# A change to a kernel

A Trainium2 kernel in Tile. Each change is traced through the code before it is run; then its result is given, and at the end why.

## The inputs

From the reference program:

~~~python
D_MODEL = 1024
BATCH = 1
SEQ = 1024
DEPTH = 1
CHUNK = 64
Q_BLOCK = 128
CONV_WIDTH = D_MODEL // 2
CONV_K = 3
DA_HEADS = 4
DA_HEAD_DIM = 64
DA_V_DIM = 2 * DA_HEAD_DIM
DA_QK_WIDTH = 2 * DA_HEADS * DA_HEAD_DIM
DA_V_WIDTH = DA_HEADS * DA_V_DIM
D_FF = 2816
ROPE_THETA = 10000.0
NORM_EPS = 1e-6
LAMBDA_STD = 0.1
IN_SPLITS = [CONV_WIDTH, CONV_WIDTH, CONV_WIDTH, DA_QK_WIDTH, DA_QK_WIDTH, DA_V_WIDTH, D_MODEL, D_MODEL]
IN_WIDTH = sum(IN_SPLITS)
kernel_name = "hybrid_conv_diffattn_macaron_block"
_drawn_inputs = setup_inputs
def setup_inputs(seed: int = 0) -> dict:
    key = jax.random.key(seed)
    ks = jax.random.split(key, 24)
    f32 = jnp.float32
    def w(k, shape, fan_in):
        return jax.random.normal(k, shape, f32) * (fan_in ** -0.5)
    def gain(k, shape):
        return 1.0 + 0.02 * jax.random.normal(k, shape, f32)
    L = DEPTH
    return {
        "x": jax.random.normal(ks[0], (BATCH, SEQ, D_MODEL), f32),
        "norm_ffn1": gain(ks[1], (L, D_MODEL)),
        "ffn1_gate": w(ks[2], (L, D_MODEL, D_FF), D_MODEL),
        "ffn1_up": w(ks[3], (L, D_MODEL, D_FF), D_MODEL),
        "ffn1_down": w(ks[4], (L, D_FF, D_MODEL), D_FF),
        "norm_mix": gain(ks[5], (L, D_MODEL)),
        "w_in": w(ks[6], (L, D_MODEL, IN_WIDTH), D_MODEL),
        "b_gate": 0.01 * jax.random.normal(ks[7], (L, 2 * D_MODEL), f32),
        "conv_w": w(ks[8], (L, CONV_K, CONV_WIDTH), CONV_K),
        "w_conv_out": w(ks[9], (L, CONV_WIDTH, D_MODEL), CONV_WIDTH),
        "lambda_q1": LAMBDA_STD * jax.random.normal(ks[10], (L, DA_HEAD_DIM), f32),
        "lambda_k1": LAMBDA_STD * jax.random.normal(ks[11], (L, DA_HEAD_DIM), f32),
        "lambda_q2": LAMBDA_STD * jax.random.normal(ks[12], (L, DA_HEAD_DIM), f32),
        "lambda_k2": LAMBDA_STD * jax.random.normal(ks[13], (L, DA_HEAD_DIM), f32),
        "subln_g": gain(ks[14], (L, DA_V_DIM)),
        "w_attn_out": w(ks[15], (L, DA_V_WIDTH, D_MODEL), DA_V_WIDTH),
        "w_o": w(ks[16], (L, D_MODEL, D_MODEL), D_MODEL),
        "norm_ffn2": gain(ks[17], (L, D_MODEL)),
        "ffn2_gate": w(ks[18], (L, D_MODEL, D_FF), D_MODEL),
        "ffn2_up": w(ks[19], (L, D_MODEL, D_FF), D_MODEL),
        "ffn2_down": w(ks[20], (L, D_FF, D_MODEL), D_FF),
        "norm_final": gain(ks[21], (D_MODEL,)),
    }
def setup_inputs(seed=0):
    import zlib
    import numpy as np
    out = dict(_drawn_inputs(seed))
    spreads = {}
    factors = {'norm_ffn1': 4.77,
     'b_gate': 26.346,
     'lambda_q1': 200.0,
     'subln_g': 41.768,
     'norm_ffn2': 21.657,
     'norm_final': 20.915,
     'lambda_q2': 43.28,
     'lambda_k2': 8.0}
    for name, (base, spread) in spreads.items():
        noise = np.random.default_rng([zlib.crc32(name.encode()), seed]).standard_normal(out[name].shape)
        drawn = base * np.exp(spread * noise) if base else spread * noise
        out[name] = __import__('jax').numpy.asarray(drawn.astype(out[name].dtype))
    for name, factor in factors.items():
        out[name] = (out[name] * factor).astype(out[name].dtype)
    return out
~~~

## The kernel

This version passes the check below. Parts that the changes do not touch are left out, as marked.

~~~python
import math
from collections import deque
from contextlib import ExitStack
import numpy as np
import concourse.bass as bass
import concourse.tile as tile
from concourse import mybir
from concourse._compat import with_exitstack
from concourse.masks import make_identity
F32 = mybir.dt.float32
F32R = mybir.dt.float32r
AF = mybir.ActivationFunctionType
ALU = mybir.AluOpType
AX = mybir.AxisListType
P = 128
SEQ = 1024
TH = 512
D = 1024
DFF = 2816
NFP = DFF // 256
NWP = 20
EPS = 1e-6
HEADS = 4
LAM_INIT = 0.8 - 0.6 * math.exp(-0.3 * 0)
NEG_BIG = -1.5e38
C_G1, C_GM, C_G2, C_GF = 0, 8, 16, 24
C_BG = 32
# ... lines 28 to 65 stand in the diff
        self.left[i] = deque()
        def first():
            self.left[i].extend(self.tiles(i))
        self.left[i].append(None)
        def step():
            l = self.left[i]
            if not l:
                return
            if l[0] is None:
# ... lines 75 to 83 stand in the diff
        l = self.left[i]
        if l and l[0] is None:
            l.popleft()
            l.extend(self.tiles(i))
# ... lines 88 to 95 stand in the diff
    PL = 0.75
    add_pool = 0.75
    lo_pool = 0.25
    b_lo_pool = 0.25
    b_hi_act = 0.85
    def __init__(self, ctx, tc, io):
        self.tc = tc
        self.nc = tc.nc
        self.io = io
        self.n = 0
        ep = lambda **kw: ctx.enter_context(tc.tile_pool(**kw))
        self.sb = ep(name="sb", bufs=1)
        self.psum = ep(name="psum", bufs=1, space=bass.MemoryType.PSUM)
        self.dram = ep(name="dram", bufs=1, space=bass.MemoryType.DRAM)
        self.acc = {}
        self.queue = deque()
        self.bg = deque()
        self.rot = self.na = 0
        self.halves = deque()
    def t(self, tag, shape, dtype=F32, bufs=None):
        self.n += 1
        return self.sb.tile(shape, dtype, tag=tag, name=f"{tag}_{self.n}", bufs=bufs or self.BUFS.get(tag, 1))
    def C(self, dtype=F32):
        return self.t("C", [P, TH], dtype)
    PS_BUFS = {"ps": 1, "sc": 2, "ot": 1, "at": 2}
    def ps(self, tag="ps"):
        self.n += 1
        w = SEQ if tag == "sc" else TH
        return self.psum.tile([P, w], F32, tag=tag, name=f"{tag}_{self.n}", bufs=self.PS_BUFS[tag])
    def psd(self):
        kind = ("sc", "at", "sc", "ps", "half", "ot", "half", "at")[self.rot % 8]
        self.rot += 1
        if kind == "half":
            return self.halves.popleft()
        r = self.ps(kind)
        if kind == "sc":
            self.halves.append(r[:, TH:])
            return r[:, :TH]
        return r
    def dt(self, name, shape):
        return self.dram.tile(shape, F32, tag=name, name=name)
    def submit(self, prep, run):
        self.queue.append((run, prep()))
        if len(self.queue) > self.AHEAD:
            self.step()
    def step(self):
        run, a = self.queue.popleft()
        run(a)
    def flush(self):
        while self.queue:
            self.step()
        self.rot, self.halves = 0, deque()
    def background(self, n=None):
        for _ in range(min(len(self.bg), n or self.BG)):
            self.bg.popleft()()
    def share(self, key, frac):
        a = self.acc.get(key, 0.0) + frac
        hit = a >= 1.0 - 1e-9
        self.acc[key] = a - 1.0 if hit else a
        return hit
    def tt(self, out, a, b, op, pool=0.0, key="tt"):
        e = self.nc.gpsimd if self.share(key, pool) else self.nc.vector
        e.tensor_tensor(out, a, b, op)
    def split(self, src, hi, lo, hi_act=1.0, lo_pool=0.0, key="s"):
        if self.share(key + "h", hi_act):
            self.nc.scalar.copy(hi, src)
# ... lines 162 to 177 stand in the diff
        mm = lambda *x, **kw: self.nc.tensor.matmul(*x, skip_group_check=True, **kw)
        for k in range(nk):
            mm(ps, a[:, 0, k], hi[:, k], start=first and k == 0, stop=False)
            mm(ps, a[:, 0, k], lo[:, k], start=False, stop=False)
            mm(ps, a[:, 1, k], hi[:, k], start=False, stop=k == nk - 1)
    def load_raw(self, src):
# ... lines 184 to 195 stand in the diff
                    bank[CHAIN[i]] = self.psd()
                ps = bank[CHAIN[i]]
                self.mm3(ps, a, b, 4, i in HEADS_OF)
                if n + 1 < len(ORDER):
# ... lines 200 to 205 stand in the diff
                else:
                    nc.vector.tensor_tensor(C[o, t], C[o, t], ps, ALU.add)
                if LAST[o, t] == i:
                    done(o, t, C[o, t])
            return prep, run
        return [job(n, i) for n, i in enumerate(ORDER)]
    def plain_jobs(self, raws, B, dones):
        made, acc = {}, {}
        def job(x, o, t, n, kk):
            def prep():
                if t == 0:
                    self.na += 1
                    a = made[x, o, kk] = self.t("AF"[self.na % 2], [P, 2, 4, P], F32R)
                    self.split(raws[x][:, o, 4 * kk : 4 * kk + 4, :], a[:, 0], a[:, 1], 1.0, self.PL, "pa")
                return made[x, o, kk]
            def run(a):
                hi, lo = B.get(PLAIN[kk, t])
                if n == 0:
                    acc[x, o, t] = self.psd()
                ps = acc[x, o, t]
                mm = self.nc.tensor.matmul
                for q in range(4):
                    mm(ps, a[:, 0, q], hi[:, q], start=n == q == 0, stop=False)
                    mm(ps, a[:, 0, q], lo[:, q], start=False, stop=False)
                    mm(ps, a[:, 1, q], hi[:, q], start=False, stop=n == 1 and q == 3)
                self.background()
                if n == 1:
                    c = self.C()
                    self.nc.scalar.copy(c, ps)
# ... lines 235 to 272 stand in the diff
            return
        a = st[t][0]
        if st[t][1] == 1:
            self.nc.vector.scalar_tensor_tensor(a, a, D * EPS / P, sq, ALU.add, ALU.add)
        else:
            self.tt(a, a, sq, ALU.add, pool, "st")
        st[t][1] += 1
    def rstd(self, ps, n, width):
        nc = self.nc
        y = self.C()[:, :width]
        v = self.C()[:, :width]
        nc.scalar.activation(y, ps, AF.Abs_reciprocal_sqrt, scale=1.0 / n)
        nc.vector.scalar_tensor_tensor(v, ps, 0.5 / n, y, ALU.mult, ALU.mult)
        nc.vector.tensor_tensor(v, v, y, ALU.mult)
        nc.vector.scalar_tensor_tensor(v, v, -1.5, y, ALU.add, ALU.mult)
        return v
    def rstd_light(self, ps, n):
        nc = self.nc
        y, v, a = self.C(), self.C(), self.C()
        nc.scalar.activation(y, ps, AF.Abs_reciprocal_sqrt, bias=self.eps, scale=1.0 / n)
        nc.vector.tensor_scalar(v, ps, 0.5 / n, 0.5 * EPS, ALU.mult, ALU.add)
        nc.scalar.activation(a, y, AF.Square)
        nc.gpsimd.tensor_tensor(v, a, v, ALU.mult)
        nc.vector.scalar_tensor_tensor(a, v, -1.5, y, ALU.add, ALU.mult)
        return a
    def setup(self):
        nc = self.nc
        self.cst = self.t("cst", [P, C_N])
        nc.sync.dma_start(self.cst, self.io["consts"])
# ... lines 302 to 306 left out
        nc.vector.tensor_scalar(self.ng, self.cst[:, 0:32], -1.0, None, ALU.mult)
    def ffn_loads(self, wg, wu):
        return [self.load_raw(wg[0]), self.load_raw(wu[0])]
    def ffn_in(self, raws, B, wg, wu, gd, j0=0):
        nc = self.nc
        for j in range(j0, NFP):
            rg, ru = raws
            G = {}
# ... lines 315 to 357 stand in the diff
            for o in range(2):
                h[o][t] = self.t("Q", [P, 4, TH])
                self.nc.sync.dma_start(h[o][t], src[o][t])
        return h
class Finish:
    ST = 0.75
    APPLY = 0.35
    def __init__(self, k, gcol, spill):
        self.k, self.gcol, self.spill = k, gcol, spill
        self.h = None
        self.st, self.cnt = {}, {0: 0, 1: 0}
        self.B = Blocks(k, 4)
    def __call__(self, o, t, j):
        k, nc = self.k, self.k.nc
        src = self.h[o][t][:, j, :]
        sq = k.C()
        nc.scalar.activation(sq, src, AF.Square)
        k.add_square(self.st, t, sq, self.ST)
        if self.B.q[o][t] is None:
            self.B.q[o][t] = k.t("Q", [P, 4, TH])
        c = self.gcol + 4 * o + j
        nc.scalar.activation(self.B.q[o][t][:, j, :], src, AF.Copy, scale=k.ng[:, c : c + 1])
        if self.spill is not None and j == 3:
            nc.sync.dma_start(self.spill[o][t], self.h[o][t])
        self.cnt[t] += 1
        if self.cnt[t] == 8:
            k.bg.append(lambda: self.scale(t))
            for a in range(2):
                for b in range(4):
                    k.bg.append(lambda a=a, b=b: self.apply(t, a, b))
            self.after(t)
    def scale(self, t):
        k = self.k
        ps = k.psd()
        with k.tc.high_priority(offset=k.HP):
            k.nc.tensor.matmul(ps, k.ones, self.st[t][0], start=True, stop=True)
            self.r = k.rstd(ps, D, TH)
    def apply(self, t, a, b):
        u = self.B.q[a][t][:, b, :]
# ... lines 397 to 403 stand in the diff
        nc = k.nc
        self.k, self.gd = k, gd
        self.h = [[None, None], [None, None]]
        raws = [k.t("Q", [P, 2, 8, P]) for _ in range(2)]
        self.st, self.r, self.s, self.A, self.acc, self.G = {}, {}, {}, {}, {}, {}
        self.B = Blocks(k, 4)
        self.B.q = self.h
        dma = nc.sync.dma_start
        for kk in range(2):
            q = slice(4 * kk, 4 * kk + 4)
            h = self.h[kk][0] = k.t("Q", [P, 4, TH])
            dma(h[:, 0:2], x[kk][0][:, 0:2])
            dma(raws[0][:, 0, q], wg[:, 0, q])
            dma(h[:, 2:4], x[kk][0][:, 2:4])
            dma(raws[0][:, 1, q], wg[:, 1, q])
            for o in range(2):
                dma(raws[1][:, o, q], wu[:, o, q])
            self.s[kk, 0] = k.t("Q", [P, 4, TH], F32R), k.t("Q", [P, 4, TH], F32R)
        for kk in range(2):
            self.h[kk][1] = k.t("Q", [P, 4, TH])
            dma(self.h[kk][1], x[kk][1])
            self.s[kk, 1] = k.t("Q", [P, 4, TH], F32R), k.t("Q", [P, 4, TH], F32R)
        self.raws = raws
# ... lines 427 to 430 left out
    def operand(self, o, t, js):
        nc = self.k.nc
        hi, lo = self.s[o, t]
        for j in js:
            src = self.h[o][t][:, j]
            nc.scalar.activation(hi[:, j], src, AF.Copy, scale=self.gain(o, j))
            nc.vector.scalar_tensor_tensor(lo[:, j], src, self.gain(o, j), hi[:, j].bitcast(F32), ALU.mult, ALU.subtract)
    def squares(self, o, t, pool):
        k, nc = self.k, self.k.nc
        for j in range(4):
            sq = k.C()
            nc.scalar.activation(sq, self.h[o][t][:, j], AF.Square)
            k.add_square(self.st, t, sq, pool)
    def norm(self, t):
        k, nc = self.k, self.k.nc
        ps = self.sc[1][:, :TH] if t == 0 else k.ps("at")
        nc.tensor.matmul(ps, k.ones, self.st[t][0], start=True, stop=True)
        self.r[t] = k.rstd(ps, D, TH)
    def apply(self, t, o):
        for j in range(4):
            u = self.h[o][t][:, j]
            self.k.nc.vector.scalar_tensor_tensor(u, u, self.gain(o, j, True), self.r[t], ALU.mult, ALU.mult)
    def weights(self, x, o, kk):
        k = self.k
        k.na += 1
        a = self.A[x, o, kk] = k.t("AF"[k.na % 2], [P, 2, 4, P], F32R)
        k.split(self.raws[x][:, o, 4 * kk : 4 * kk + 4, :], a[:, 0], a[:, 1], 1.0, 0.5, "pa")
    def mm(self, x, o, t, kk):
        k = self.k
        if kk == 0:
            if t == 1 and x == 0:
                self.acc[x, o] = self.sc[1 - o][:, TH:]
            else:
                self.acc[x, o] = k.ps({(0, 1, 0): "ps", (0, 1, 1): "ot", (1, 1, 1): "ps"}.get((t, x, o), "at"))
        ps, a, (hi, lo) = self.acc[x, o], self.A[x, o, kk], self.s[kk, t]
        for q in range(4):
            for n, (y, z) in enumerate(((0, hi), (0, lo), (1, hi))):
                k.nc.tensor.matmul(ps, a[:, y, q], z[:, q], start=kk == q == n == 0, stop=kk == 1 and q == 3 and n == 2)
    def ev(self, x, o, t):
        k, nc = self.k, self.k.nc
        c = k.C()
        nc.vector.scalar_tensor_tensor(c, self.acc.pop((x, o)), -1.0, self.r[t], ALU.mult, ALU.mult)
        if x == 0:
            nc.scalar.activation(c, c, AF.Silu)
            self.G[o, t] = c
# ... lines 476 to 482 stand in the diff
        B = self.B.get
        self.sc = [k.ps("sc"), k.ps("sc")]
        for _ in range(self.WARM):
            k.nc.tensor.matmul(self.sc[0][:, :P], k.ones, k.ones, start=True, stop=True)
        self.operand(0, 0, (0, 1))
        self.weights(0, 0, 0)
        self.operand(0, 0, (2, 3))
# ... lines 490 to 507 left out
        raws = load()
# ... lines 509 to 520 left out
        B(1)
        self.apply(0, 1)
        self.mm(*XO[0], 1, 1)
        B(2)
        for x, o in XO[1:]:
            self.mm(x, o, 1, 1)
        self.apply(1, 1)
# ... lines 528 to 534 stand in the diff
        super().__init__(k, gcol, spill)
        self.ud = {x: k.dt(f"ud{x[0]}{x[1]}", [P, 4, TH]) for x in ((0, 1),)}
    def apply(self, t, a, b):
        super().apply(t, a, b)
        if (a, t) in self.ud:
            self.k.nc.sync.dma_start(self.ud[a, t][:, b, :], self.B.q[a][t][:, b, :])
class FinishOut(Finish):
    def apply(self, t, a, b):
        super().apply(t, a, b)
        self.k.nc.sync.dma_start(self.k.io["out"][a, t, :, b, :], self.B.q[a][t][:, b, :])
    def after(self, t):
        pass
class Mixer:
    def __init__(self, k):
        self.k = k
        d = k.dt
        self.qk = {(w, p): d(f"qk{w}{p}", [4, 64, SEQ]) for w in "qk" for p in range(2)}
        self.vd = [d(f"vd{h}", [P, SEQ]) for h in range(HEADS)]
        self.yd = [[d(f"yd{a}{t}", [P, 2, TH]) for t in range(2)] for a in range(2)]
        self.od = [[d(f"od{a}{t}", [P, 2, TH]) for t in range(2)] for a in range(2)]
        self.gd = [[d(f"gd{w}{j}", [P, 4, TH]) for j in range(4)] for w in range(2)]
        self.zd = [d(f"zd{j}", [P, SEQ]) for j in range(4)]
    def constants(self):
# ... lines 558 to 560 left out
        mm = k.C()
# ... lines 562 to 566 left out
        lam = k.C()
        lv = k.C()[:, 0:256]
        nc.sync.dma_start(lv, k.io["lambdas"])
        nc.vector.tensor_tensor(lam[:, 0:64], lv[:, 0:64], lv[:, 64:128], ALU.mult)
        nc.vector.tensor_tensor(lam[:, 64:128], lv[:, 128:192], lv[:, 192:256], ALU.mult)
        ls = k.t("lams", [P, 4])
        nc.vector.tensor_reduce(ls[:, 0:2], lam[:, 0:128].rearrange("p (a b) -> p a b", b=64), AX.X, ALU.add)
        nc.scalar.activation(ls[:, 2:4], ls[:, 0:2], AF.Exp)
        self.nlam = k.t("nlam", [P, 1])
        nc.vector.tensor_tensor(self.nlam, ls[:, 3:4], ls[:, 2:3], ALU.subtract)
        nc.vector.tensor_scalar(self.nlam, self.nlam, LAM_INIT, None, ALU.subtract)
        self.gsub = k.t("gsub", [P, 1])
        nc.vector.tensor_scalar(self.gsub, k.cst[:, C_SUB : C_SUB + 1], -(1.0 - LAM_INIT), None, ALU.mult)
    def rope_done(self, which, p):
        k, nc = self.k, self.k.nc
        X = {}
        def done(o, t, c):
            X[o, t] = c
            if (1 - o, t) not in X:
                return
            x1, x2 = X[0, t], X[1, t]
            cos, sin = self.cs[:, 0, t * TH : (t + 1) * TH], self.cs[:, 1, t * TH : (t + 1) * TH]
            b, d = k.C(), k.C()
            tt = lambda *a: k.tt(*a, 0.5, "rope")
            tt(b, x2, sin, ALU.mult)
            tt(d, x1, sin, ALU.mult)
            tt(x1, x1, cos, ALU.mult)
            tt(x2, x2, cos, ALU.mult)
            tt(x1, x1, b, ALU.subtract)
            tt(x2, x2, d, ALU.add)
            dst = self.qk[which, p]
            for hh, x in ((0, x1), (1, x2)):
                for c4 in range(4):
                    nc.sync.dma_start(dst[c4, 32 * hh : 32 * hh + 32, t * TH : (t + 1) * TH], x[32 * c4 : 32 * c4 + 32, :])
        return done
    def v_done(self, p):
        def done(o, t, c):
            self.k.nc.sync.dma_start(self.vd[2 * p + o][:, t * TH : (t + 1) * TH], c)
        return done
    def conv_done(self, j):
        k, nc = self.k, self.k.nc
        X, Z = {}, {}
        def done(o, t, c):
            X[o, t] = c
            if (1 - o, t) not in X:
                return
            z = Z[t] = k.t("C", [P, TH + 2])
            k.tt(z[:, 2:], X[1, t], X[0, t], ALU.mult, 1.0, "z")
            if len(Z) < 2:
                return
            nc.gpsimd.memset(Z[0][:, 0:2], 0.0)
            nc.vector.tensor_copy(Z[1][:, 0:2], Z[0][:, TH:])
            w = lambda a: k.cst[:, C_CW + 3 * j + a : C_CW + 3 * j + a + 1]
            for th in range(2):
                zc, z = X[0, th], Z[th]
                nc.scalar.mul(zc, z[:, 2:], w(2))
                nc.vector.scalar_tensor_tensor(zc, z[:, 1 : TH + 1], w(1), zc, ALU.mult, ALU.add)
                nc.vector.scalar_tensor_tensor(zc, z[:, 0:TH], w(0), zc, ALU.mult, ALU.add)
                nc.sync.dma_start(self.zd[j][:, th * TH : (th + 1) * TH], zc)
        return done
    def bg_done(self, jp):
        k, nc = self.k, self.k.nc
        def done(o, t, c):
            zc = k.C()
            nc.sync.dma_start(zc, self.zd[2 * jp + o][:, t * TH : (t + 1) * TH])
            k.tt(c, c, zc, ALU.mult, 1.0, "bg")
            nc.sync.dma_start(self.yd[jp][t][:, o, :], c)
# ... lines 634 to 637 left out
    def gate_done(self, w, j):
        k, nc = self.k, self.k.nc
        def done(o, t, c):
            if w == 0:
                nc.scalar.activation(c, c, AF.Sigmoid, bias=self.gate_bias(w, j, o))
            nc.sync.dma_start(self.gd[w][j][:, 2 * o + t, :], c)
        return done
    PAIRS = ([("k", 0), ("q", 0), ("v", 0), ("k", 1), ("q", 1), ("v", 1)]
# ... lines 646 to 653 left out
    def done(self, idx):
        pr = self.PAIRS[idx]
        return {"k": lambda: self.rope_done("k", pr[1]), "q": lambda: self.rope_done("q", pr[1]),
                "v": lambda: self.v_done(pr[1]), "c": lambda: self.conv_done(pr[1]),
                "b": lambda: self.bg_done(pr[1]), "g": lambda: self.gate_done(pr[1], pr[2])}[pr[0]]()
    def head(self, h):
# ... lines 660 to 682 left out
        for a, vraw in enumerate(vraws):
            tp = k.ps("at")
            for b in range(4):
                nc.tensor.transpose(tp[:, b * P : (b + 1) * P], vraw[:, b * P : (b + 1) * P], self.ident)
            src = tp.rearrange("p (b n) -> p b n", n=P)
# ... lines 688 to 699 left out
    def score(self, h, qp, qb, s):
# ... lines 701 to 703 left out
        sc = k.ps("sc")
# ... lines 705 to 710 left out
        self.sc[h, qp, qb, s] = sc[:, :n]
    def peak(self, h, qp, qb, s):
        k, nc = self.k, self.k.nc
        sc = self.sc[h, qp, qb, s]
# ... lines 715 to 718 left out
    def expo(self, h, qp, qb, s):
        k, nc = self.k, self.k.nc
        sc = self.sc.pop((h, qp, qb, s))
# ... lines 722 to 741 left out
        tp = k.ps("at").rearrange("p (b q n) -> p b q n", b=2, q=2)
# ... lines 743 to 748 left out
    def turned(self, h, qp, i):
# ... lines 750 to 753 left out
        at = self.at[h, qp, i] = k.t("A", [P, 2, 2, 2, P], F32R)
# ... lines 755 to 761 left out
    def av(self, h, qp, i):
# ... lines 763 to 765 left out
        at = self.at.pop((h, qp, i))
        v = self.kv[h][1]
        if i == 0:
            self.ot[h, qp] = k.ps("ot")[:, :256]
        ot = self.ot[h, qp]
# ... lines 771 to 786 left out
        self.tp, self.at, self.ot = {}, {}, {}
        units = [(h, qp) for h in range(HEADS) for qp in (range(4) if h % 2 == 0 else range(3, -1, -1))]
        for i, _ in enumerate(self.head(0)):
            if i in self.FIRST:
                fill()
        for _ in self.load_q(*units[0]):
# ... lines 793 to 857 left out
    def plain(self, idxs, f):
        k, nc = self.k, self.k.nc
        H = {(0, 0): f.B.get(1), (1, 0): f.B.get(2), (1, 1): f.B.get(3)}
        for x in ((0, 1),):
            u = k.t("Q", [P, 4, TH])
            nc.sync.dma_start(u, f.ud[x])
            hi, lo = k.t("Q", [P, 4, TH], F32R), k.t("Q", [P, 4, TH], F32R)
# ... lines 865 to 868 left out
        raw = {}
# ... lines 870 to 880 left out
        for n, (i, o) in enumerate(todo):
            a = ws
            _, w, j = self.PAIRS[i]
            for t in range(2):
# ... lines 885 to 887 left out
                for kk in range(2) if t == 0 else (1, 0):
                    hi, lo = H[kk, t]
# ... lines 890 to 912 left out
    def merge(self, w, yq, wsrc, m):
        k, nc = self.k, self.k.nc
        def weights(n, j, o):
            raw = k.t("C", [P, 4, P])
# ... lines 917 to 961 left out
    def run(self, raws, f, load_h, done, pre):
        k, nc, io = self.k, self.k.nc, self.k.io
        B = f.B
        self.kv, self.qs, self.e, self.sc = {}, {}, {}, {}
# ... lines 966 to 973 left out
        project(k.plain_jobs(raws[:2], B, [self.done(0), self.done(1)]))
        for idx in range(2, ns):
            project(k.pair_jobs(raws[idx], B, self.done(idx)))
        k.flush()
        ET = mybir.EngineType
        with k.tc.manual_schedule(engines={ET.PE, ET.DVE, ET.Activation, ET.Pool}):
            m = [[k.t("Q", [P, 4, TH]) for t in range(2)] for a_ in range(2)]
            yq = [[None, None], [None, None]]
            def values():
                for t in range(2):
                    for a in range(2):
                        yq[a][t] = k.t("Q", [P, 2, 2, TH], F32R)
                        y = [k.C(), k.C()]
                        for j in range(2):
                            nc.sync.dma_start(y[j], self.yd[a][t][:, j])
                        yield
                        for j in range(2):
                            k.split(y[j], yq[a][t][:, 0, j], yq[a][t][:, 1, j], 1.0, 1.0, "y")
            oq = [[None, None], [None, None]]
            def normed():
                Y = {}
                for t in (1, 0):
                    Y[t] = k.t("Q", [P, 4, TH])
                    for a in range(2):
                        nc.sync.dma_start(Y[t][:, 2 * a : 2 * a + 2], self.od[a][t])
                for t in (1, 0):
                    pss = []
                    for a in range(2):
                        oq[a][t] = k.t("Q", [P, 2, 2, TH], F32R)
                    for i in range(4):
                        sq = k.C()
                        nc.scalar.activation(sq, Y[t][:, i], AF.Square)
                        pss.append(k.psd())
                        nc.tensor.matmul(pss[i], k.ones, sq, start=True, stop=True)
                        yield
                    for i in range(4):
                        y = Y[t][:, i]
                        r = k.rstd_light(pss[i], P)
                        nc.vector.scalar_tensor_tensor(y, y, self.gsub, r, ALU.mult, ALU.mult)
                        k.split(y, oq[i // 2][t][:, 0, i % 2], oq[i // 2][t][:, 1, i % 2], 1.0, 0.0, "oq")
                        yield
            def filling():
                yield from self.plain(range(ns, NWP), f)
                for _ in late:
                    pass
                yield from self.merge(0, yq, io["w_conv_out"], m)
            late = values()
            fill = filling()
            next(fill)
            self.attend(lambda: next(fill, None), late)
            self.settle()
        self.dense = True
        k.rot, k.halves = 0, deque()
        for _ in normed():
            next(fill, None)
            next(fill, None)
        for _ in fill:
# ... lines 1031 to 1049 stand in the diff
    raws = {}
    k.setup()
    ET = mybir.EngineType
    with tc.manual_schedule(engines={ET.PE, ET.DVE, ET.Activation, ET.Pool}):
        f = Start(k, xq, io["ffn1_gate"][0], io["ffn1_up"][0], g1d)
        r = f.run(lambda: [k.load_raw(io[n][1]) for n in ("ffn1_gate", "ffn1_up")])
    k.ffn_in(r, f.B, io["ffn1_gate"], io["ffn1_up"], g1d, 1)
# ... lines 1057 to 1059 left out
    k.ffn_out(xq, g1d, io["ffn1_down"], f, lambda: raws.update(m=mix.loads()))
    f2 = Finish(k, C_G2, h2d)
    mix.run(raws["m"], f, lambda: k.load_h(h1d), f2,
            lambda: raws.update(f2=k.ffn_loads(io["ffn2_gate"], io["ffn2_up"])))
    k.ffn_in(raws["f2"], f2.B, io["ffn2_gate"], io["ffn2_up"], g2d)
    f = FinishOut(k, C_GF, None)
    k.ffn_out(h2d, g2d, io["ffn2_down"], f)
    k.flush()
    k.background(100)
def _pairs(w, cols):
    kt = w.shape[0] // P
# ... lines 1071 to 1073 left out
def _quads(w):
    kt = w.shape[0] // P
# ... lines 1076 to 1085 left out
def _w_in(w):
    c = {"xc": 0, "bg": 512, "cg": 1024, "q": 1536, "k": 2048, "v": 2560, "gc": 3072, "ga": 4096}
    tiles = []
    for kind, *r in Mixer.PAIRS:
        if kind in "kq":
            for half in range(2):
                tiles.append(np.concatenate([c[kind] + (4 * r[0] + i) * 64 + 32 * half + np.arange(32) for i in range(4)]))
        elif kind == "v":
            tiles += [c["v"] + (2 * r[0] + o) * P + np.arange(P) for o in range(2)]
        elif kind == "c":
            tiles += [c[n] + r[0] * P + np.arange(P) for n in ("xc", "cg")]
        elif kind == "b":
            tiles += [c["bg"] + (2 * r[0] + o) * P + np.arange(P) for o in range(2)]
        else:
            tiles += [c["gc" if r[0] == 0 else "ga"] + (r[1] + 4 * o) * P + np.arange(P) for o in range(2)]
    return _pairs(w[:, np.concatenate(tiles)], list(range(2 * NWP)))
def kernel(**inputs):
# ... lines 1103 to 1105 left out
    seq = list(range(DFF // P))
# ... lines 1107 to 1132 left out
    io = {n: nc.dram_tensor(f"in_{n}", a.shape, F32, kind="ExternalInput").ap() for n, a in arrays.items()}
    io["out"] = nc.dram_tensor("out_0", (2, 2, P, 4, TH), F32, kind="ExternalOutput").ap()
# ... lines 1135 to 1140 left out
~~~

## The check

Each version is built for the chip and then run in the instruction-level simulator with its race detector on. The run must end, and the outputs must be finite and agree with the reference within bounds. A version can fail by a data race, a semaphore race, a deadlock, NaN or inf, wrong values, a read of memory that it has not written, or a refusal by the build. The simulator fills memory that was never written with NaN and refuses most reads of bytes that still belong to an earlier tile. Tile gives a tile its slot at its first write; tiles of one tag take their slots in the order in which the code first writes them, while other ready work may be reordered; a deadlock over slots is found when the kernel is built.

## Change 1, to the kernel above

~~~diff
--- before.py
+++ after.py
@@ -28,38 +28,25 @@
 C_CW = 48
 C_SUB = 60
 C_N = 61
-ORDER = (2, 1, 6, 7, 4, 5, 3)
-A_STEPS = {6: (((0, 0), (0, 0), (1, 0), -1), (None, (1, 1), (0, 0), -1), ((0, 1), (0, 1), None, -1)),
-           5: (((1, 0), (1, 0), (1, 1), 1),)}
-A_USE = {1: (0, 0), 2: (0, 1), 3: (0, 1), 4: (1, 1), 5: (1, 0), 6: None, 7: (0, 0)}
-B_STEPS = {6: (((0, 1), (1, 1), (0, 1), -1), ((0, 0), (0, 1), (0, 0), 1)),
-           4: (((1, 0), (1, 0), (0, 0), -1),),
-           5: (((0, 0), (1, 1), (0, 0), -1),)}
+ORDER = (2, 1, 7, 6, 4, 5, 3)
+A_STEPS = {7: (((0, 0), (0, 0), (1, 0), -1),), 6: (((0, 0), (1, 1), (0, 0), -1),), 5: (((1, 0), (1, 0), (1, 1), 1),)}
+A_POST = {6: (((0, 1), (0, 1), (0, 0), -1),)}
+A_USE = {1: (0, 0), 2: (0, 1), 3: (0, 1), 4: (1, 1), 5: (1, 0), 6: (0, 0), 7: (0, 0)}
+B_STEPS = {7: (((0, 1), (1, 1), (0, 1), -1),), 6: (((0, 0), (0, 1), (0, 0), 1),),
+           4: (((1, 0), (1, 0), (0, 0), -1),), 5: (((0, 0), (1, 1), (0, 0), -1),)}
 B_USE = {1: (0, 0), 2: (1, 0), 3: (1, 1), 4: (1, 0), 5: (0, 0), 6: (0, 0), 7: (0, 1), 9: (0, 1)}
-CHAIN = {2: "z", 1: "x", 6: "x", 7: "x", 4: "x", 5: "y", 3: "y"}
-HEADS_OF = (2, 1, 5)
-TAKES = {2: (0, 0), 1: (0, 0), 6: (0, 1), 7: (1, 1), 4: (1, 0), 5: (1, 1), 3: (0, 1)}
+CHAIN = {2: "z", 1: "x", 7: "w", 6: "x", 4: "w", 5: "x", 3: "x"}
+HEADS_OF = (2, 1, 7)
+TAKES = {2: (0, 0), 1: (0, 0), 7: (1, 1), 6: (1, 0), 4: (1, 0), 5: (1, 1), 3: (0, 1)}
 LAST = {(0, 0): 1, (1, 0): 4, (1, 1): 5, (0, 1): 3}
-FIRST_USE = (((1, 0), (0, 1), (0, 0)), ((0, 0), (0, 0), (0, 1)), ((1, 1), (1, 0), (1, 1)), ((0, 1), (1, 1), (1, 0)))
+A_FIRST = {2: (0, 1), 1: (0, 0), 7: (1, 0), 6: (1, 1)}
+C_FIRST = {2: (0, 0), 7: (1, 1), 6: (1, 0), 3: (0, 1)}
 PLAIN = {(0, 0): 1, (1, 0): 2, (0, 1): 9, (1, 1): 3}
-class Blocks:
-    def __init__(self, k, nk):
-        self.k, self.nk = k, nk
-        self.q = [[None, None], [None, None]]
+class Operands:
+    def __init__(self, k):
+        self.k = k
         self.made = {}
         self.left = {}
-    def tiles(self, i):
-        k = self.k
-        if i not in self.made:
-            self.made[i] = (k.t("Q", [P, self.nk, TH], F32R), k.t("Q", [P, self.nk, TH], F32R))
-        hi, lo = self.made[i]
-        def one(c):
-            for dst, a, b, sign in B_STEPS.get(i, ()):
-                d, a, b = (self.q[x][t][:, c, :] for x, t in (dst, a, b))
-                k.tt(d, a, b, ALU.add if sign > 0 else ALU.subtract, k.add_pool, "add")
-            x, t = B_USE[i]
-            k.split(self.q[x][t][:, c, :], hi[:, c], lo[:, c], k.b_hi_act, k.b_lo_pool, "b")
-        return [lambda c=c: one(c) for c in range(self.nk)]
     def plan(self, i):
         if i in self.left or i in self.made:
             return
@@ -75,9 +62,8 @@
                 l.popleft()
                 first()
             l.popleft()()
-        for _ in range(self.nk):
+        for _ in range(self.pieces(i)):
             self.k.bg.append(step)
-        self.step = step
     def get(self, i):
         if i not in self.left and i not in self.made:
             self.plan(i)
@@ -88,8 +74,46 @@
         while l:
             l.popleft()()
         return self.made[i]
+class Blocks(Operands):
+    def __init__(self, k, nk):
+        super().__init__(k)
+        self.nk = nk
+        self.q = [[None, None], [None, None]]
+    def pieces(self, i):
+        return self.nk
+    def tiles(self, i):
+        k = self.k
+        hi, lo = self.made[i] = (k.t("Q", [P, self.nk, TH], F32R), k.t("Q", [P, self.nk, TH], F32R))
+        def one(c):
+            for dst, a, b, sign in B_STEPS.get(i, ()):
+                d, a, b = (self.q[x][t][:, c, :] for x, t in (dst, a, b))
+                k.tt(d, a, b, ALU.add if sign > 0 else ALU.subtract, k.add_pool, "add")
+            x, t = B_USE[i]
+            k.split(self.q[x][t][:, c, :], hi[:, c], lo[:, c], k.b_hi_act, k.b_lo_pool, "b")
+        return [lambda c=c: one(c) for c in range(self.nk)]
+class Stream(Operands):
+    def __init__(self, k, src, chunks):
+        super().__init__(k)
+        self.src, self.chunks = src, chunks
+        self.raw = {}
+    def load(self, x):
+        i, c = x
+        j0, j1 = self.chunks[c]
+        r = self.raw[x] = self.k.t("Q", [P, j1 - j0, TH], F32R)
+        self.k.nc.sync.dma_start(r.bitcast(F32), self.src[i][:, j0:j1, :])
+    def spans(self, x):
+        j0, j1 = self.chunks[x[1]]
+        return [slice(a, min(a + 2, j1 - j0)) for a in range(0, j1 - j0, 2)]
+    def pieces(self, x):
+        return len(self.spans(x))
+    def tiles(self, x):
+        k = self.k
+        lo = self.raw.pop(x)
+        hi = k.t("Q", list(lo.shape), F32R)
+        self.made[x] = hi, lo
+        return [lambda s=s: k.split(lo[:, s].bitcast(F32), hi[:, s], lo[:, s], 1.0, k.b_lo_pool, "b") for s in self.spans(x)]
 class K:
-    BUFS = {"Q": 18, "A": 4, "F": 4, "C": 10, "Sa": 2}
+    BUFS = {"Q": 19, "A": 4, "F": 4, "C": 10}
     AHEAD = 4
     BG = 4
     HP = 400
@@ -162,16 +186,13 @@
         else:
             self.nc.vector.tensor_copy(hi, src)
         self.tt(lo, src, hi.bitcast(F32), ALU.subtract, lo_pool, key + "l")
+    def a_sums(self, steps, get, pool=None):
+        for dst, a, b, sign in steps:
+            self.tt(get(*dst), get(*a), get(*b), ALU.add if sign > 0 else ALU.subtract, self.add_pool if pool is None else pool, "add")
     def make_a(self, i, get, nk):
         self.na += 1
         o = self.t("AF"[self.na % 2], [P, 2, nk, P], F32R)
-        tmp = None
-        if i == 6:
-            tmp = self.t("Sa", [P, 4, P])[:, :nk]
-        at = lambda x: tmp if x is None else get(*x)
-        for dst, a, b, sign in A_STEPS.get(i, ()):
-            self.tt(at(dst), at(a), at(b), ALU.add if sign > 0 else ALU.subtract, self.add_pool, "add")
-        self.split(at(A_USE[i]), o[:, 0], o[:, 1], 1.0, self.lo_pool, "a")
+        self.split(get(*A_USE[i]), o[:, 0], o[:, 1], 1.0, self.lo_pool, "a")
         return o
     def mm3(self, ps, a, b, nk, first=True):
         hi, lo = b
@@ -184,12 +205,16 @@
         r = self.t("Q", [P, 2, 8, P])
         self.nc.sync.dma_start(r, src)
         return r
-    def pair_jobs(self, raw, B, done):
+    def pair_jobs(self, raw, B, done, single=None):
         nc = self.nc
         C, bank = {}, {}
         def job(n, i):
             def prep():
-                return self.make_a(i, lambda o, k: raw[:, o, 4 * k : 4 * k + 4, :], 4)
+                get = lambda o, k: raw[:, o, 4 * k : 4 * k + 4, :]
+                self.a_sums(A_STEPS.get(i, ()), get)
+                a = self.make_a(i, get, 4)
+                self.a_sums(A_POST.get(i, ()), get)
+                return a
             def run(a):
                 b = B.get(i)
                 if i in HEADS_OF:
@@ -200,6 +225,9 @@
                     B.plan(ORDER[n + 1])
                 self.background()
                 o, t = TAKES[i]
+                if (o, t) not in C and LAST[o, t] == i and single is not None:
+                    single(o, t, ps)
+                    return
                 if (o, t) not in C:
                     C[o, t] = self.C()
                     nc.scalar.copy(C[o, t], ps)
@@ -235,38 +263,59 @@
                     dones[x](o, t, c)
             return prep, run
         return [job(x, o, t, n, kk) for t in range(2) for n, kk in enumerate((t, 1 - t)) for x in range(len(raws)) for o in range(2)]
-    def two(self, a, b, first):
-        if first:
-            return [a[0], b[0], a[1], b[1]] + a[2:] + b[2:]
+    def two(self, a, b):
         return [x for ab in zip(a, b) for x in ab]
-    def res_chunk(self, B, Wq, h, nk, scale, done=None, pre=None):
+    def res(self, nks, W, B, key, h, scale, done, ahead=None, pre=None):
         nc = self.nc
         bank = {}
-        def job(n, i, j):
+        steps = [(i, c) for i in ORDER for c in range(len(nks))]
+        end = len(nks) - 1
+        def job(m, i, c, j):
+            nk = nks[c]
+            get = lambda o, k: W(o, k, c)[:, :nk, j * P : (j + 1) * P]
+            both = lambda o, k: W(o, k, c)[:, :nk, j * P : (j + 2) * P]
             def prep():
-                if n == 0 and j == 0:
-                    B.get(i)
-                if j == 0 and n + 1 < 7:
-                    B.plan(ORDER[n + 1])
-                return self.make_a(i, lambda o, k: Wq[o][k][:, :nk, j * P : (j + 1) * P], nk)
+                if m == 0 and j == 0:
+                    B.get(key(i, c))
+                if j == 0 and m + 1 < len(steps):
+                    B.plan(key(*steps[m + 1]))
+                if j % 2 == 0:
+                    self.a_sums(A_STEPS.get(i, ()), both)
+                a = self.make_a(i, get, nk)
+                if j % 2:
+                    self.a_sums(A_POST.get(i, ()), lambda o, k: W(o, k, c)[:, :nk, (j - 1) * P : (j + 1) * P])
+                return a
             def run(a):
-                b = B.get(i)
-                if i in HEADS_OF:
-                    bank[CHAIN[i], j] = self.psd()
+                b = B.get(key(i, c))
+                if c == 0 and i in HEADS_OF:
+                    if CHAIN[i] == "x":
+                        if j % 2 == 0:
+                            bank["sc"] = self.ps("sc")
+                        bank["x", j] = bank["sc"][:, j % 2 * TH : (j % 2 + 1) * TH]
+                    else:
+                        bank[CHAIN[i], j] = self.ps(("at", "ps", "at", "ot")[j])
                 ps = bank[CHAIN[i], j]
-                self.mm3(ps, a, b, nk, i in HEADS_OF)
-                self.background(2 if done is None else None)
+                self.mm3(ps, a, b, nk, c == 0 and i in HEADS_OF)
+                self.background(2 if i in (2, 1, 7, 6) else None)
+                if c < end:
+                    return
                 o, t = TAKES[i]
                 hs = h[o][t][:, j, :]
                 nc.vector.scalar_tensor_tensor(hs, ps, scale, hs, ALU.mult, ALU.add)
-                if done is not None and LAST[o, t] == i:
+                if i == 4:
+                    done(0, 0, j)
+                if LAST[o, t] == i != 1:
                     done(o, t, j)
             return prep, run
-        for n, i in enumerate(ORDER):
-            if n == 4 and pre is not None:
+        for m, (i, c) in enumerate(steps):
+            if ahead is not None:
+                for x in range(3) if m == 0 else (2,):
+                    if m + x < len(steps):
+                        ahead(*steps[m + x])
+            if (i, c) == (5, end) and pre is not None:
                 pre()
             for j in range(4):
-                self.submit(*job(n, i, j))
+                self.submit(*job(m, i, c, j))
     def add_square(self, st, t, sq, pool):
         if t not in st:
             st[t] = [sq, 1]
@@ -315,43 +364,58 @@
             def gate_done(o, t, c, G=G):
                 G[o, t] = c
                 nc.scalar.activation(c, c, AF.Silu)
+            def gate_single(o, t, ps, G=G):
+                G[o, t] = self.C()
+                nc.scalar.activation(G[o, t], ps, AF.Silu)
             def up_done(o, t, c, G=G, j=j):
-                g = G[o, t]
-                self.tt(g, g, c, ALU.mult, 0.75, "gu")
-                nc.sync.dma_start(gd[o][t][:, j, :], g)
+                self.tt(G[o, t], G[o, t], c, ALU.mult, 0.75, "gu")
+                self.finished(G, o, t, gd, j)
+            def up_single(o, t, ps, G=G, j=j):
+                nc.vector.tensor_tensor(G[o, t], G[o, t], ps, ALU.mult)
+                self.finished(G, o, t, gd, j)
             if j == 0:
                 jobs = self.plain_jobs((rg, ru), B, (gate_done, up_done))
             else:
-                jobs = self.two(self.pair_jobs(rg, B, gate_done), self.pair_jobs(ru, B, up_done), False)
+                jobs = self.two(self.pair_jobs(rg, B, gate_done, gate_single), self.pair_jobs(ru, B, up_done, up_single))
             for n, (p, r) in enumerate(jobs):
                 if n == 2 and j + 1 < NFP:
                     raws = [self.load_raw(wg[j + 1]), self.load_raw(wu[j + 1])]
                 self.submit(p, r)
-    OUT = 0.1, 0.1, 0.4, 1.0
+    def finished(self, G, o, t, gd, j):
+        nc = self.nc
+        G[o, t, "done"] = True
+        i = {(0, 0): 1, (1, 0): 2, (1, 1): 3}.get((o, t))
+        if i:
+            nc.sync.dma_start(gd[i][:, j, :], G[o, t])
+        if not all((a, b, "done") in G for a in range(2) for b in range(2)):
+            return
+        t1, t2, t4, t3 = self.C(), self.C(), self.C(), G[0, 1]
+        for i, d, a, b, op in ((5, t1, G[0, 1], G[0, 0], ALU.subtract), (7, t3, G[1, 1], G[0, 1], ALU.subtract),
+                               (6, t2, t3, G[0, 0], ALU.add), (4, t4, G[1, 0], t2, ALU.subtract)):
+            self.tt(d, a, b, op, 0.5, "t")
+            nc.sync.dma_start(gd[i][:, j, :], d)
+    OUT = 0.0, 0.0, 0.0
     CH = ((0, 3), (3, 7), (7, 11))
     def ffn_out(self, hsrc, gd, wd, done, pre=None):
         nc = self.nc
-        h = [[None, None], [None, None]]
-        normal = self.lo_pool, self.b_lo_pool, self.add_pool, self.b_hi_act
-        self.lo_pool, self.b_lo_pool, self.add_pool, self.b_hi_act = self.OUT
-        for c, (j0, j1) in enumerate(self.CH):
-            nk = j1 - j0
-            B = Blocks(self, nk)
-            Wq = [[None, None], [None, None]]
-            for (k, t), (o, kk), (ho, ht) in FIRST_USE:
-                B.q[k][t] = self.t("Q", [P, nk, TH])
-                nc.sync.dma_start(B.q[k][t], gd[k][t][:, j0:j1, :])
-                Wq[o][kk] = self.t("Q", [P, nk, TH])
-                nc.sync.dma_start(Wq[o][kk], wd[kk, o, :, j0:j1, :])
-                if h[ho][ht] is None:
-                    h[ho][ht] = self.t("Q", [P, 4, TH])
-                    nc.sync.dma_start(h[ho][ht], hsrc[ho][ht])
-            if c == len(self.CH) - 1:
-                done.h = h
-                self.res_chunk(B, Wq, h, nk, 0.5, done, pre)
-            else:
-                self.res_chunk(B, Wq, h, nk, 0.5)
-        self.lo_pool, self.b_lo_pool, self.add_pool, self.b_hi_act = normal
+        h = done.h = [[None, None], [None, None]]
+        normal = self.lo_pool, self.b_lo_pool, self.add_pool
+        self.lo_pool, self.b_lo_pool, self.add_pool = self.OUT
+        B = Stream(self, gd, self.CH)
+        W = {}
+        def ahead(i, c):
+            B.load((i, c))
+            if i in A_FIRST:
+                o, kk = A_FIRST[i]
+                j0, j1 = self.CH[c]
+                W[o, kk, c] = self.t("Q", [P, j1 - j0, TH])
+                nc.sync.dma_start(W[o, kk, c], wd[kk, o, :, j0:j1, :])
+            if i in C_FIRST and c == 1:
+                o, t = C_FIRST[i]
+                h[o][t] = self.t("Q", [P, 4, TH])
+                nc.sync.dma_start(h[o][t], hsrc[o][t])
+        self.res([b - a for a, b in self.CH], lambda *x: W[x], B, lambda i, c: (i, c), h, 0.5, done, ahead, pre)
+        self.lo_pool, self.b_lo_pool, self.add_pool = normal
     def load_h(self, src):
         h = [[None, None], [None, None]]
         for t in range(2):
@@ -397,7 +461,7 @@
         with self.k.tc.high_priority(offset=self.k.HP):
             self.k.tt(u, u, self.r, ALU.mult, self.APPLY, "u")
     def after(self, t):
-        for i in (1, 2) if t == 0 else (3, 9, 6):
+        for i in (1, 2) if t == 0 else (3, 9, 7):
             self.B.plan(i)
 class Start:
     def __init__(self, k, x, wg, wu, gd):
@@ -476,7 +540,7 @@
         else:
             g = self.G[o, t]
             k.tt(g, g, c, ALU.mult, 1.0, "gu")
-            nc.sync.dma_start(self.gd[o][t][:, 0, :], g)
+            k.finished(self.G, o, t, self.gd, 0)
     def run(self, load):
         k = self.k
         XO = [(0, 0), (0, 1), (1, 0), (1, 1)]
@@ -528,7 +592,7 @@
         for x, o in XO:
             self.ev(x, o, 1)
         self.apply(1, 0)
-        self.B.plan(6)
+        self.B.plan(7)
         return raws
 class FinishMix(Finish):
     def __init__(self, k, gcol, spill):
@@ -1031,19 +1095,19 @@
             pass
         for _ in self.merge(1, oq, io["w_attn_out"], m):
             pass
-        W = [[None, None], [None, None]]
-        for _, (o, kk), _ in FIRST_USE:
-                W[o][kk] = k.t("Q", [P, 4, TH])
-                nc.sync.dma_start(W[o][kk], io["w_o"][kk, o])
+        W = {}
+        for o, kk in A_FIRST.values():
+            W[o, kk] = k.t("Q", [P, 4, TH])
+            nc.sync.dma_start(W[o, kk], io["w_o"][kk, o])
         done.h = load_h()
         Bm = Blocks(k, 4)
         Bm.q = m
-        k.res_chunk(Bm, W, done.h, 4, 1.0, done, pre)
+        k.res([4], lambda o, kk, c: W[o, kk], Bm, lambda i, c: i, done.h, 1.0, done, None, pre)
 @with_exitstack
 def block_kernel(ctx, tc, io):
     k = K(ctx, tc, io)
     quads = lambda name: [[k.dt(f"{name}{o}{t}", [P, 4, TH]) for t in range(2)] for o in range(2)]
-    gquads = lambda name: [[k.dt(f"{name}{o}{t}", [P, NFP, TH]) for t in range(2)] for o in range(2)]
+    gquads = lambda name: {i: k.dt(f"{name}{i}", [P, NFP, TH]) for i in ORDER}
     h1d, h2d = quads("h1d"), quads("h2d")
     g1d, g2d = gquads("g1d"), gquads("g2d")
     xq = [[io["x"][o, t] for t in range(2)] for o in range(2)]
~~~

### Trace

1. Hunks in order.
- Tables: new ORDER, steps, chains ("w" replaces "y"), TAKES; HEADS_OF = (2, 1, 7).
- `Operands` base; `Blocks` and a new `Stream` (Q tiles, hi new, lo in place).
- BUFS: Q 18 to 19, tag "Sa" dropped.
- `a_sums`, `make_a` without a temporary, `A_POST`.
- `pair_jobs`: in-place sums and a `single` exit that reads PSUM.
- `res_chunk` becomes `res`: PSUM by direct `self.ps(...)`, no `psd()`; the loop is product outside, chunk inside.
- `ffn_in` / `finished`: seven DRAM operands per gate tensor.
- `ffn_out`: `Stream` plus `ahead` loads.
- `after`, `Start`: plan 7 in place of 6.
- Mixer tail: W dictionary, `k.res([4], ...)`; `gquads` keyed by product.

2. Algebra. A: product 7 makes A00-A10 in (0,0); product 6 makes A11-(A00-A10) there; `A_POST[6]` makes A01 minus that. B: 7 makes B11-B01, 6 adds B00, 4 makes B10 minus that sum, 5 makes B01-B00. Chain x holds P1, then +P6, +P5, +P3; w holds P7, then +P4. C00 = P2+P1; C10 = (P1+P6)+(P7+P4); C11 = P7+(P1+P6+P5); C01 = P1+P6+P5+P3. Each is the Winograd form, because every take reads the chain at its right moment. `finished` gives t1 = B01-B00 for 5, t3 = B11-B01 for 7, t2 = t3+B00 for 6, t4 = B10-t2 for 4: the same operands. t1 reads G[0,1] before t3 overwrites it, an order that Tile's access history keeps.

3. Is B01 lost before product 9 reads it? `after(1)` plans (3, 9, 7), and the bg queue is first in, first out, so 9 splits q[0][1] before 7's step changes it. `plain` reads B01 from `f.ud`, written by `apply`. Closed.

4. Legality. `up_single` and `gate_single` read PSUM on VectorE and ScalarE with one PSUM input each; GpSimd gets only SBUF in `finished`. `self.OUT` is now three values, unpacked into three names. Legal.

5. Space. Q 19 x 8192 = 155648; A and F 16384 each; C 10 x about 2080 = 20800. The sum is 209216 bytes, against about 208 KiB = 212992 in the Trainium skill's SBUF size table. Small tiles must fit in about 3,600 bytes: cst 244, ng 128, ones and ident about 512 each, a few columns more. The remaining tags are in left-out lines, so the total cannot be formed; the printed ones fit.

6. PSUM rotation. `psd()` walks `("sc", "at", "sc", "ps", "half", "ot", "half", "at")`. An "sc" call takes a two-bank tile, returns its first half and queues `r[:, TH:]` in `halves`; two calls later in the cycle a "half" takes it. Tag sc has 2 slots. The old `res_chunk` went on through `psd()`, so the rotation continued. The new `res` leaves `rot` and `halves` untouched and asks for sc directly. Question: what do they hold when `res` begins?

7. First `ffn_in` runs j = 1..10. In the printed lines Start takes its banks by `k.ps`, so rot begins at 0. Each j has two `pair_jobs` with three heads: 6 calls, 60 in all. 60 % 8 = 4. Through `two`, the last j makes the calls g2 54 (half), u2 55 (at), g1 56 (sc), u1 57 (at), g7 58 (sc), u7 59 (ps). So when the last pair is over, `halves` holds two entries: the second half of tile 56 and that of tile 58, neither used yet. No printed line between `ffn_in` and `ffn_out` resets them; `flush()` does, but neither function calls it. Lines 1057-1059 are left out; `mix` and the new `f` must be made there.

8. Who takes those halves? Inside `res` nothing calls `psd()` but `Finish.scale`, through the background. At i = 4, last chunk, j = 3, `done(0, 0, 3)` and then `done(1, 0, 3)` bring `cnt[0]` to 8, and `scale(0)` is appended to bg. Runs of products 5 and 3, 24 of them with up to 4 background items each, follow, so `scale(0)` is traced inside this `res`. Its `psd()` is rot 60: "half". It pops the second half of tile 56 and writes it with `matmul(ps, k.ones, self.st[t][0], ...)`. `scale(1)`, if it is next, gets rot 61, "ot".

9. Slots of sc. Tiles 56 and 58 hold the two slots. At i = 1, c = 0, `res` takes `bank["sc"] = self.ps("sc")` for j = 0 and again for j = 2. Both are read and written until product 3, so both slots are wanted at once. One can be that of 58 if nothing more uses it. The other must be that of 56, and a tile is released only after all of its accessors, which now include the matmul and `rstd` of `scale(0)`.

10. Does `scale(0)` depend on the x chain of j = 2, 3? Its moving operand `st[0][0]` sums the squares of h[0][0] and h[1][0] over every j. `hs` for (0,0), j = 2 is updated at i = 1 by `scalar_tensor_tensor(hs, ps, scale, hs, ...)`, where ps is `bank["x", 2]`, that second new sc tile. So: x of j = 2 waits for tile 56's slot; tile 56 waits for `scale(0)`; `scale(0)` waits for h[0][0][:, 2]; that waits for x of j = 2. Reordering other ready work cannot break it, and `high_priority` changes only preference. The cycle is over dependencies, not over engine order.

11. Could g1's tile be free by another path? `halves` holds a view of `r`, not a fresh tile, so the write is an access to tile 56 itself. Does the second half of 58 matter too? It stays queued for rot 62, which at the latest falls to a later `psd()` unless a flush comes first; this can only tighten the sc slots. The same shape in the old code closed, because its own `psd()` calls at rot 60 and 62 used up both halves before a new sc was asked for.

12. Remaining places. z, w of `res` reuse at/ps/ot: z of each j is read at the end of product 2, before w of that j starts at 7, so those close. `Stream` splits lo in place over `src`; hi is written first by the ScalarE copy and the subtraction reads src at the element it writes, so no stale value.

13. Weighing. The algebra, operands and visible space hold. The cycle over the two sc slots in the first `ffn_out` depends on no schedule and is met when the build allocates slots, ahead of any numerical check. The one reservation is the three unseen lines before `ffn_out`. The forecast is a deadlock.

Verdict before the run: it deadlocks (chance of passing: 8 in 100).

### Result

The version deadlocked.

~~~text
DeadlockException: Deadlock detected!
Tile F_445_3634 (needed by I-3635, InstTensorCopy from kernel.py::185) is waiting for a slot of tag 'F' of pool 'sb' (bufs=4); all of that tag's slots are held by F_428_3500, F_431_3537, F_435_3573, F_439_3603.
Tile sc_436_3576 (needed by I-3577, InstMatmult from kernel.py::199) is waiting for a slot of tag 'sc' of pool 'psum' (bufs=2); all of that tag's slots are held by sc_368_3067, sc_372_3106.
Tile Q_450_3699 (needed by I-3700, InstDMACopy from kernel.py::103) is waiting for a slot of tag 'Q' of pool 'sb' (bufs=19); all of that tag's slots are held by Q_392_3265, Q_394_3269, Q_395_3271, Q_397_3275, Q_408_3366, Q_409_3368, Q_419_3427, Q_420_3429, Q_422_3446, Q_426_3496, Q_427_3498, Q_429_3515, Q_433_3569, Q_434_3571, Q_437_3586, Q_442_3628, Q_443_3630, Q_444_3632, Q_446_3649.
Tile A_447_3654 (needed by I-3655, InstTensorCopy from kernel.py::185) is waiting for a slot of tag 'A' of pool 'sb' (bufs=4); all of that tag's slots are held by A_430_3521, A_432_3553, A_438_3591, A_441_3616.
If the tiles on a line above must be live at the same time, raise bufs= for their tag or give some of them another tag.
  line 1199, in kernel: with tile.TileContext(nc, schedule_with_timeline_sim=True) as tc:
~~~

## Trying a fix

Steps 7 to 10 found it: sc_436_3576 is the new bank of `res`, and sc_368_3067 and sc_372_3106 are tiles 56 and 58, whose queued halves outlive `ffn_in`. The repair must drop the halves and keep `scale` off sc, since rotation 0 would ask for sc again.

~~~diff
--- before.py
+++ after.py
@@ -287,4 +287,6 @@
                 return a
             def run(a):
+                if m == 0 and j == 0:
+                    self.rot, self.halves = 0, deque()
                 b = B.get(key(i, c))
                 if c == 0 and i in HEADS_OF:
@@ -453,5 +455,5 @@
     def scale(self, t):
         k = self.k
-        ps = k.psd()
+        ps = k.ps("at")
         with k.tc.high_priority(offset=k.HP):
             k.nc.tensor.matmul(ps, k.ones, self.st[t][0], start=True, stop=True)
~~~

The reset stands in the first run, after every queued job of `ffn_in`, so no later write holds an old sc tile. `scale(0)` is traced after product 4 has read the w banks, so an at slot comes free without product 3. `scale(1)` takes one at tile beside the next rotation, which closes. The risk is a second deadlock over the 19 Q slots near product 5, where `pre` loads through unseen lines, or small tiles that overrun the space. Chance of passing: 70 in 100.

The patched version passed the check.

The run confirms that the reset and the at bank together end the deadlock; neither hunk was tested alone, and the patched version was not run on a chip. The feared lack of Q slots did not appear. The patch cures the fault and keeps the seven stored operands. It gives up the part of `scale` in the rotation, also outside `res`. The Mixer's `res` call gets both hunks.

## Why change 1 failed

By the Tile rules a tile's slot comes free only after all its accessors, and a half-tile is a view of the whole tile. A new `sc` tile that can get no slot but an older tile's therefore must not be needed by the very work that feeds a later write through that older tile's queued half. The old `res_chunk` took its heads by `psd()`, so calls 60 and 62 used both halves before a new tile was asked for.

On a chip. The build stops while the instructions are being ordered, so no program exists and nothing reaches a chip.

The trace in hindsight. The forecast was right, by the true cause. Steps 7 to 10 decided it, and the message settles the doubt about the left-out lines before `ffn_out`.

Step 6 is false in "two calls later in the cycle a "half" takes it": index 0 is taken at 4 and index 2 at 6, four calls later. The later counts do not use it.

Steps 9 and 10 closed the cycle on the second new tile, for j = 2, supposing tile 58 free. Both old slots are held, and the tile that waits is the first new one, for j = 0. Step 11 had left 58 open; the unseen lines of the mixer are still needed to say who takes its half. The patched version drops both halves, so the question falls away there.

To carry over. When a routine stops drawing from a shared rotation of PSUM tiles and asks for the same tag directly, count which half-tiles the rotation still holds at that point and who touches them later.
